# A change to a kernel

A Trainium2 kernel in raw Bass. Each change is traced through the code before it is run; then its result is given, and at the end why.

## The inputs

From the reference program:

~~~python
D_MODEL = 1024
BATCH = 1
SEQ = 1024
DEPTH = 1
DEC_BATCH = 8
DEC_SEQ = 4
PAST_LEN = 2048
PAGE_SIZE = 128
HEAD_DIM = 64
MIX_WIDTH = D_MODEL
DIFF_HEADS = MIX_WIDTH // (4 * HEAD_DIM)
DIFF_WIDTH = DIFF_HEADS * 2 * HEAD_DIM
DIL_WIDTH = MIX_WIDTH - DIFF_WIDTH
DIL_HEADS = DIL_WIDTH // HEAD_DIM
DIL_CONFIGS = ((128, 1), (512, 4), (2048, 16))
MAX_WINDOW = max(w for w, _ in DIL_CONFIGS)
PROJ_WIDTH = 3 * DIFF_WIDTH + 3 * DIL_WIDTH
ROPE_THETA = 10000.0
ATTN_SCALE = HEAD_DIM ** -0.5
Q_BLOCK = 128
N_KEYS = 128
N_EXPERTS = N_KEYS * N_KEYS
PEER_HEADS = 8
PEER_QDIM = 256
PEER_TOPK = 16
PEER_BLOCK = 128
NORM_EPS = 1e-6
SUBLN_EPS = 1e-5
NEG_INF = -1e30
kernel_name = "hymba_diffattn_dilated_peer_adaln_step"
_drawn_inputs = setup_inputs
def setup_inputs(seed: int = 0) -> dict:
    key = jax.random.key(seed)
    ks = jax.random.split(key, 24)
    f32 = jnp.float32
    n_pages = PAST_LEN // PAGE_SIZE
    n_used = DEC_BATCH * n_pages
    n_pool = n_used + max(1, n_used // 4)
    win_buf = min(MAX_WINDOW, PAST_LEN)
    def nrm(k, shape, s=1.0):
        return jax.random.normal(k, shape, f32) * s
    page_table = jax.random.permutation(ks[6], n_pool)[:n_used].reshape(DEC_BATCH, n_pages).astype(jnp.int32)
    return {
        "x_prompt": nrm(ks[0], (BATCH, SEQ, D_MODEL)),
        "x_sample": nrm(ks[1], (DEC_BATCH, DEC_SEQ, D_MODEL)),
        "cache_k_diff": nrm(ks[2], (DEPTH, n_pool, PAGE_SIZE, DIFF_HEADS, 2 * HEAD_DIM)),
        "cache_v_diff": nrm(ks[3], (DEPTH, n_pool, PAGE_SIZE, DIFF_HEADS, 2 * HEAD_DIM)),
        "state_k_win": nrm(ks[4], (DEPTH, DEC_BATCH, win_buf, DIL_HEADS, HEAD_DIM)),
        "state_v_win": nrm(ks[5], (DEPTH, DEC_BATCH, win_buf, DIL_HEADS, HEAD_DIM)),
        "page_table": page_table,
        "c_prompt": nrm(ks[7], (BATCH, D_MODEL)),
        "c_sample": nrm(ks[8], (DEC_BATCH, D_MODEL)),
        "ada_w": nrm(ks[9], (DEPTH, D_MODEL, 6 * D_MODEL), D_MODEL ** -0.5),
        "ada_b": nrm(ks[10], (DEPTH, 6 * D_MODEL), 0.01),
        "norm_attn_g": 1.0 + nrm(ks[11], (DEPTH, D_MODEL), 0.01),
        "norm_ffn_g": 1.0 + nrm(ks[12], (DEPTH, D_MODEL), 0.01),
        "w_in": nrm(ks[13], (DEPTH, D_MODEL, PROJ_WIDTH), D_MODEL ** -0.5),
        "w_o": nrm(ks[14], (DEPTH, MIX_WIDTH, D_MODEL), MIX_WIDTH ** -0.5),
        "diff_lambda": nrm(ks[15], (DEPTH, 4, HEAD_DIM), 0.1),
        "diff_subln_g": 1.0 + nrm(ks[16], (DEPTH, 2 * HEAD_DIM), 0.01),
        "peer_wq": nrm(ks[17], (DEPTH, D_MODEL, PEER_HEADS * PEER_QDIM), D_MODEL ** -0.5),
        "peer_keys": nrm(ks[18], (DEPTH, PEER_HEADS, 2, N_KEYS, PEER_QDIM // 2), (PEER_QDIM // 2) ** -0.5),
        "peer_u": nrm(ks[19], (DEPTH, N_EXPERTS, D_MODEL), D_MODEL ** -0.5),
        "peer_v": nrm(ks[20], (DEPTH, N_EXPERTS, D_MODEL), PEER_HEADS ** -0.5),
        "final_norm_g": 1.0 + nrm(ks[21], (D_MODEL,), 0.01),
    }
def setup_inputs(seed=0):
    import zlib
    import numpy as np
    out = dict(_drawn_inputs(seed))
    spreads = {}
    factors = {'ada_b': 3.217,
     'norm_attn_g': 6.442,
     'norm_ffn_g': 23.991,
     'diff_subln_g': 38.915,
     'final_norm_g': 29.862}
    for name, (base, spread) in spreads.items():
        noise = np.random.default_rng([zlib.crc32(name.encode()), seed]).standard_normal(out[name].shape)
        drawn = base * np.exp(spread * noise) if base else spread * noise
        out[name] = __import__('jax').numpy.asarray(drawn.astype(out[name].dtype))
    for name, factor in factors.items():
        out[name] = (out[name] * factor).astype(out[name].dtype)
    return out
~~~

## The kernel

This version passes the check below. Parts that the changes do not touch are left out, as marked.

~~~python
import math
from contextlib import ExitStack
import concourse.bass as bass
import numpy as np
from concourse import mybir
ACT = mybir.ActivationFunctionType
ALU = mybir.AluOpType
AX = mybir.AxisListType
F32 = mybir.dt.float32
F32R = mybir.dt.float32r
U32 = mybir.dt.uint32
I32 = mybir.dt.int32
ds = bass.ds
P = 128
D = 1024
KC = D // P
TP = 1024
NT = TP // P
NSEQ, SQ = 8, 4
TS = NSEQ * SQ
T = TP + TS
GROUP = 512
PROJ = 6 * GROUP
HD = 64
CH = GROUP // P
PAST = 2048
PAGES = PAST // P
NCOND = 1 + NSEQ
# ... lines 29 to 33 left out
NK = 128
PH = 8
TOPK = 16
NHC = 2 * PH
SHIFT1, SCALE1, GATE1, SHIFT2, SCALE2, GATE2 = range(6)
ND = 5
DT = ND * P
NBD, WD = 2, DT // 2
GTK = T - DT
GP = NT - ND
# ... lines 44 to 61 left out
def host_tables():
    half = HD // 2
# ... lines 64 to 75 left out
    row, part = np.arange(P) % SQ, np.arange(P) // TS
    keys = part[:, None] * (PAST // (P // TS)) + np.arange(PAST // (P // TS))[None, :]
    late = np.where(part[:, None] == P // TS - 1, PAST + np.arange(SQ)[None, :], 4 * PAST)
# ... lines 79 to 82 left out
    return {
# ... lines 84 to 88 left out
        "t_gsel": np.tile(np.eye(TS, dtype=np.float32), (P // TS, 1)),
# ... lines 90 to 93 left out
def project(nc, io, keep):
    ORDER = (5, 4, 2, 1, 0, 3)
    ROPE = (4, 1, 0, 3)
    UNITS = 6 * (NT + 1)
    BANKS = 4
    RAW = 3
    HALF = KC // 2
# ... lines 101 to 107 stand in the diff
        def sb(name, shape, dt=F32):
            return ctx.enter_context(nc.sbuf_tensor(name, shape, dt))
        xT = keep.OT
        hi = sb("p_hi", [P, KC, T], F32R)
        lo = sb("p_lo", [P, KC, T], F32R)
        whi = sb("p_whi", [P, 2, KC, GROUP], F32R)
        wlo = sb("p_wlo", [P, 2, KC, GROUP], F32R)
        raw = sb("p_raw", [P, RAW, HALF * GROUP])
        work = sb("p_work", [P, 2, T])
        rstd = sb("p_rstd", [P, T])
        cT = sb("p_cT", [P, KC, NCOND])
# ... lines 119 to 131 stand in the diff
        rope = room[:, (RING + 2) * GROUP:(RING + 2) * GROUP + (NT + 1) * 2 * HD].rearrange("p (i n) -> p i n", n=2 * HD)
        pj = ctx.enter_context(nc.psum_tensor("p_pj", [P, BANKS, GROUP], F32))
        pT = ctx.enter_context(nc.psum_tensor("p_pT", [P, 512], F32))
        pM = ctx.enter_context(nc.psum_tensor("p_pM", [P, GROUP], F32))
        pX = ctx.enter_context(nc.psum_tensor("p_pX", [P, CH, P], F32))
        small_in = nc.alloc_semaphore("p_small_in")
        rope_in = nc.alloc_semaphore("p_rope_in")
        x_in = [nc.alloc_semaphore(f"p_x_in{k}") for k in range(KC)]
        raw_in = [nc.alloc_semaphore(f"p_raw_in{u}") for u in range(RAW)]
# ... lines 141 to 156 left out
        whi_done = nc.alloc_semaphore("p_whi_done")
        wlo_done = nc.alloc_semaphore("p_wlo_done")
        h_done = nc.alloc_semaphore("p_h_done")
        hi_done = nc.alloc_semaphore("p_hi_done")
        lo_done = nc.alloc_semaphore("p_lo_done")
        late_done = nc.alloc_semaphore("p_late_done")
# ... lines 163 to 168 stand in the diff
        stored = [nc.alloc_semaphore(f"p_stored{u}") for u in range(RING)]
        tail = nc.alloc_semaphore("p_tail")
        dve = Steps(nc, "p_dve")
        ks = {1: "k_diff", 2: "v_diff", 4: "k_win", 5: "v_win"}
        loads = [("w", n) for n in range(2)]
        for phase in range(PHASES):
            loads += [("ada", KC * phase + k) for k in range(KC)] + [("w", 2 * phase + 2 + n) for n in range(2)]
        loads += [("w", n) for n in range(2 * PHASES + 2, 12)]
        place = {what: n for n, what in enumerate(loads)}
        def own_of(n):
            return slice(CUT * n, CUT * (n + 1))
        def group(n):
            return ORDER[n // (NT + 1)]
        def tile(n):
            return n % (NT + 1)
        def part(n):
# ... lines 185 to 190 stand in the diff
            return n + 1 - ropes(n)
        with nc.Block() as block:
            @block.sync
            def _(sp):
                def wait_slot(n):
                    if n >= RAW:
                        kind, m = loads[n - RAW]
                        if kind == "ada":
# ... lines 199 to 204 stand in the diff
                    g, half = ORDER[m // 2], m % 2
                    rows_of = io["w_in"][0, half * HALF * P:(half + 1) * HALF * P, g * GROUP:(g + 1) * GROUP]
                    sp.dma_start(raw[:, n % RAW].rearrange("p (k n) -> p k n", k=HALF),
                                 rows_of.rearrange("(k p) n -> p k n", p=P)).then_inc(raw_in[n % RAW], 16)
                def load_ada(m):
                    n = place["ada", m]
                    wait_slot(n)
                    phase, k = m // KC, m % KC
                    sp.dma_start(raw[:, n % RAW], io["ada_w"][0, k * P:(k + 1) * P, phase * BLOCKS * P:(phase + 1) * BLOCKS * P]
                                 ).then_inc(raw_in[n % RAW], 16)
# ... lines 215 to 233 left out
                sp.dma_start(names[0:NMOD, :], io["ada_b"][0].rearrange("(k p) -> k p", p=P)).then_inc(small_in, 16)
                for n, g in enumerate(("norm_attn_g", "norm_ffn_g")):
                    sp.dma_start(names[NMOD + n * KC:NMOD + (n + 1) * KC, :],
                                 io[g][0].rearrange("(k p) -> k p", p=P)).then_inc(small_in, 16)
                sp.dma_start(names[NMOD + 2 * KC:NMOD + 3 * KC, :],
                             io["final_norm_g"].rearrange("(k p) -> k p", p=P)).then_inc(small_in, 16)
                sp.dma_start(names[NMOD + 3 * KC:NMOD + 3 * KC + 1, :], io["diff_subln_g"]).then_inc(small_in, 16)
                sp.dma_start(lam, io["diff_lambda"]).then_inc(small_in, 16)
# ... lines 242 to 247 stand in the diff
                    load_w(m)
                for m in range(KC):
                    load_ada(m)
# ... lines 251 to 256 stand in the diff
                for n in range(UNITS):
# ... lines 258 to 264 stand in the diff
                    for gi in range(3, 6):
                        if n in range((NT + 1) * (gi - 1) + 2, (NT + 1) * (gi - 1) + 4):
                            load_w(2 * gi + n - (NT + 1) * (gi - 1) - 2)
                    store(n)
                    if n == 2 * (NT + 1) + RING:
                        for m, name in ((NT, "v_win_sample"), (2 * NT + 1, "k_win_sample")):
                            sp.wait_ge(stored[m % RING], 16 * transfers(m))
# ... lines 272 to 279 left out
            def _(act):
                def split_w(m):
                    n = place["w", m]
                    act.wait_ge(raw_in[n % RAW], 16 * (n // RAW) + 16)
                    gi, half = m // 2, m % 2
                    if gi >= 2:
                        act.wait_ge(proj_done, (NT + 1) * (gi - 1))
                    nc.scalar.activation(whi[:, gi % 2, half * HALF:(half + 1) * HALF],
                                         raw[:, n % RAW].rearrange("p (k n) -> p k n", k=HALF), ACT.Copy).then_inc(whi_done, 1)
                def row(phase):
# ... lines 290 to 293 left out
                    nc.scalar.activation(mrow[:], pM[:], ACT.Copy).then_inc(row_out, 1)
                act.wait_ge(small_in, 16 * NSMALL)
# ... lines 296 to 298 left out
                act.wait_ge(turned, 1)
                for k in range(KC):
                    act.wait_ge(x_in[k], 16)
# ... lines 302 to 313 stand in the diff
                        nc.scalar.activation(hi[:, k, own], work[:, k % 2, own], ACT.Identity,
# ... lines 315 to 323 stand in the diff
                            act.wait_ge(stored[n % RING], 16 * transfers(n - RING))
                        nc.scalar.activation(rows[part(n), n % RING], pj[part(n), n % BANKS], ACT.Copy).then_inc(v_rows, 1)
                    for phase in range(1, PHASES):
                        if n == ADA_AT[phase] + KC:
                            row(phase)
# ... lines 329 to 332 left out
            def _(pe):
                def chunk(m):
# ... lines 335 to 339 left out
                    for j in range(4):
                        mm = nc.tensor.matmul(pM[32 * j:32 * j + NCOND, :], cT[:, k, :],
                                              raw[:, n % RAW, j * GROUP:(j + 1) * GROUP], start=(k == 0),
                                              stop=(k == KC - 1), skip_group_check=True)
                    mm.then_inc(ada_used, 1)
                def turn_row(phase):
                    pe.wait_ge(row_out, phase + 1)
                    if phase:
                        pe.wait_ge(mod_out, phase)
# ... lines 349 to 354 stand in the diff
                        pe.wait_ge(wlo_done, 2 * gi + 2)
                    if n >= BANKS:
                        if group(n - BANKS) in ROPE:
                            pe.wait_ge(rope_read, ropes(n - BANKS))
                        else:
# ... lines 360 to 365 stand in the diff
                            pe.wait_ge(lo_done, KC * (i // 4) + k + 1)
                        if gi == 0 and i == NT and k == 0:
                            pe.wait_ge(late_lo, 1)
                        mm = split_product(nc, pj[:, n % BANKS], hi[:, k, cols], lo[:, k, cols], whi[:, gi % 2, k],
                                           wlo[:, gi % 2, k], k == 0, k == KC - 1)
                    mm.then_inc(proj_done, 1)
# ... lines 372 to 381 left out
                for k in range(KC):
                    pe.wait_ge(squared, k + 1)
                    for b in range(NBK):
                        mm = nc.tensor.matmul(pj[:, b, 0:W], keep.ones[:], work[:, k % 2, b * W:(b + 1) * W],
                                              start=(k == 0), stop=(k == KC - 1), skip_group_check=True)
                    mm.then_inc(summed, 1)
                for m in range(KC):
                    chunk(m)
# ... lines 390 to 395 stand in the diff
                        if n == ADA_AT[phase] + KC:
                            turn_row(phase)
            @block.vector
            def _(v):
                def params(phase):
                    v.wait_ge(row_turned, phase + 1)
# ... lines 402 to 470 left out
                nc.vector.tensor_copy(cT[:], pT[:, 0:KC * NCOND].rearrange("p (k s) -> p k s", k=KC)).then_inc(turned_out, 1)
                nc.vector.tensor_copy(keep.param[:], pT[:, 128:128 + NMOD + 3 * KC + 1]).then_inc(turned_out, 1)
                v.wait_ge(lam_all, 1)
                step(v, dve, nc.vector.tensor_copy(keep.neglam[:], pT[:, 256:257]))
# ... lines 475 to 480 stand in the diff
                v.wait_ge(root_done, 1)
                step(v, dve, nc.vector.reciprocal(rstd[:], rstd[:]))
# ... lines 483 to 500 left out
            def _(pool):
                def low_w(m):
                    n = place["w", m]
                    pool.wait_ge(whi_done, m + 1)
                    gi, half = m // 2, m % 2
# ... lines 506 to 513 stand in the diff
WIN_SHARE = (PAST - SQ) // WIN_SHARES
assert WIN_SHARES * WIN_SHARE == PAST - SQ
def copy_window(eng, io, t, j):
# ... lines 517 to 525 left out
def prompt_attn(nc, io, keep):
    NB = NT
# ... lines 528 to 530 left out
    BANKS = 2
    with ExitStack() as ctx:
        def sb(name, shape, dt=F32):
            return ctx.enter_context(nc.sbuf_tensor(name, shape, dt))
# ... lines 535 to 538 left out
        S = sb("a_S", [P, LEAD, 2, TP])
        A = sb("a_A", [P, 2, 2, TP])
        AT = sb("a_AT", [P, 2, 2, NB, P])
# ... lines 542 to 545 left out
        pS = ctx.enter_context(nc.psum_tensor("a_pS", [P, 2, TP], F32))
        pT = ctx.enter_context(nc.psum_tensor("a_pT", [P, BANKS, 4, P], F32))
        pO = ctx.enter_context(nc.psum_tensor("a_pO", [P, 2, 512], F32))
# ... lines 549 to 558 left out
        mixed = nc.alloc_semaphore("a_mixed")
# ... lines 560 to 577 left out
        with nc.Block() as block:
# ... lines 579 to 595 left out
            def _(pe):
# ... lines 597 to 607 left out
                def scores(t):
# ... lines 609 to 614 left out
                    for c0 in range(0, w, 512):
                        c1 = min(w, c0 + 512)
                        for s in range(2):
                            rows = slice(HD * s, HD * s + HD)
                            mm = nc.tensor.matmul(pS[:, s, c0:c1], qkT[rows, j % 2, 0, i * P:(i + 1) * P],
# ... lines 620 to 631 left out
                def mix(t):
# ... lines 633 to 638 left out
                    for k in range(i + 1):
                        if units(j) == 1:
                            mm = nc.tensor.matmul(pO[:, t % 2, 0:P], vv[:, j % 2, k], AT[:, t % 2, 0, k], start=(k == 0),
                                                  stop=(k == i))
                        else:
                            for s in range(2):
                                rows = slice(HD * s, HD * s + HD)
                                mm = nc.tensor.matmul(pO[rows, t % 2, 0:P], vv[:, j % 2, k, rows], AT[:, t % 2, s, k],
# ... lines 647 to 749 left out
W = T // NBK
# ... lines 751 to 753 left out
def sample_attn(nc, io, keep):
    R = 2 * CH * SQ
# ... lines 756 to 761 left out
        def sb(name, shape, dt=F32):
            return ctx.enter_context(nc.sbuf_tensor(name, shape, dt))
        bias = sb("s_bias", [P, 2, SW])
        gsel = sb("s_gsel", [P, R])
# ... lines 766 to 770 left out
        S = sb("s_S", [P, SW])
# ... lines 772 to 788 left out
        pT = pR[:, 2].rearrange("p (q n) -> p q n", q=PB)
# ... lines 790 to 792 left out
        small_in = nc.alloc_semaphore("s_small_in")
# ... lines 794 to 984 left out
    BANKS = 4
# ... lines 986 to 989 left out
        def sb(name, shape, dt=F32):
            return ctx.enter_context(nc.sbuf_tensor(name, shape, dt))
        whi = sb("o_whi", [P, KC, KC, P], F32R)
        wlo = sb("o_wlo", [P, KC, KC, P], F32R)
        raw = sb("o_raw", [P, 2, KC, P])
        sq = sb("o_sq", [P, 2, WIDE])
        part = sb("o_part", [P, 2, WIDE])
        hg = sb("o_hg", [P, 2, OWN])
        rstd = sb("o_rstd", [P, WIDE])
        late = sb("o_late", [P, KC, TS])
# ... lines 1000 to 1004 left out
        pj = ctx.enter_context(nc.psum_tensor("o_pj", [P, BANKS, 512], F32))
# ... lines 1006 to 1017 left out
        whi_done = nc.alloc_semaphore("o_whi_done")
        wlo_done = nc.alloc_semaphore("o_wlo_done")
# ... lines 1020 to 1088 left out
                def split_w(n):
                    act.wait_ge(wo_in[n % 2], 16 * (n // 2) + 16)
                    nc.scalar.activation(whi[:, n], raw[:, n % 2], ACT.Copy).then_inc(whi_done, 1)
# ... lines 1092 to 1156 left out
                def low_w(n):
                    pool.wait_ge(whi_done, n + 1)
                    nc.gpsimd.tensor_tensor(wlo[:, n], raw[:, n % 2], whi[:, n], ALU.subtract).then_inc(wlo_done, 1)
# ... lines 1160 to 1314 left out
def peer_route(nc, io, keep):
    HALF = P // 2
    GT = 4
    SLOTS = 4
# ... lines 1319 to 1321 left out
    NGT = P // GT
    GROUPS = NGT // 2
    ORDER = list(range(ND)) + [NT] + list(range(ND, NT))
# ... lines 1325 to 1332 left out
    WIDE = (GTK, DT)
# ... lines 1334 to 1336 left out
    with ExitStack() as ctx:
        def sb(name, shape, dt=F32):
            return ctx.enter_context(nc.sbuf_tensor(name, shape, dt))
# ... lines 1340 to 1348 left out
        place = sb("r_place", [P, PH, TOPK], U32)
        part = sb("r_part", [P, 4, PH * TOPK], U32)
# ... lines 1351 to 1366 left out
        S = spare[:, at0 + 2 * DT:at0 + 4 * DT].rearrange("p (u i n) -> p u i n", u=2, i=ND)
# ... lines 1368 to 1374 left out
        pS = ctx.enter_context(nc.psum_tensor("q_pS", [P, 3, 4, NK], F32))
        pq = pG[:].rearrange("p s t n -> p s (t n)").rearrange("p (u b) n -> p u b n", u=2)
        EARLY = NQ
# ... lines 1378 to 1380 left out
        uu = nc.alloc_sbuf_tensor_at("r_u", [P, 2, KC, P], F32, offset=keep.g_at)[:]
        kept_turned = nc.alloc_sbuf_tensor_at("r_kept", [P, ND - 2, 3 * P], F32, offset=keep.g_at + 4 * 2 * D)[:]
        pout = nc.alloc_sbuf_tensor_at("r_pout", [P, 2, DT], F32, offset=keep.g_at + 4 * KC * GTK)[:]
        uh, ul = wh, wl
        pa = pS[:, 0:2].rearrange("p u t n -> p u (t n)")
        wq_in = [nc.alloc_semaphore(f"q_wq_in{u}") for u in range(2)]
        u_in = [nc.alloc_semaphore(f"r_u_in{u}") for u in range(2)]
        uh_done = nc.alloc_semaphore("r_uh_done")
        ul_done = nc.alloc_semaphore("r_ul_done")
# ... lines 1390 to 1431 left out
        def half_at(n):
            return next(g for g in range(ND * NGT) if made_by(g) >= PER_HALF * (n + 1))
        with nc.Block() as block:
            @block.sync
            def _(sp):
# ... lines 1437 to 1461 left out
                def load_u(e):
                    if e >= 2:
                        sp.wait_ge(ul_done, e - 1)
                    sp.dma_start(uu[:, e % 2], io["peer_ut"][CQ * e]).then_inc(u_in[e % 2], 16)
                def store_p(e):
                    sp.wait_ge(p_out, NBD * e + NBD)
                    sp.dma_start(io["s_p"][e], pout[:, e % 2]).then_inc(p_stored[e % 2], 16)
                load(0)
                sp.wait_ge(queried, 2 * NHC)
                for e in range(2):
                    load_u(e)
                for done in range(ND * NGT):
                    for n in range(1, LATE):
# ... lines 1475 to 1488 stand in the diff
            def _(v):
                def rows(i, g):
                    pickT = pickTs[:, i % 2]
                    v.wait_ge(pick_out, i + 1)
                    if NGT * i + g >= SLOTS:
                        v.wait_ge(spread, NGT * i + g - SLOTS + 1)
# ... lines 1495 to 1710 left out
                def split_u(e):
                    act.wait_ge(u_in[e % 2], 16 * (e // 2) + 16)
                    if e >= 2:
                        act.wait_ge(dotted, NBD * (e - 2) + NBD)
                    nc.scalar.activation(uh[:, e % 2], uu[:, e % 2], ACT.Copy).then_inc(uh_done, 1)
# ... lines 1716 to 1760 left out
            def _(pool):
# ... lines 1762 to 1769 left out
                def low_u(e):
                    pool.wait_ge(uh_done, e + 1)
                    nc.gpsimd.tensor_tensor(ul[:, e % 2], uu[:, e % 2], uh[:, e % 2], ALU.subtract).then_inc(ul_done, 1)
                for i in range(ND):
                    pickT = pickTs[:, i % 2]
                    pool.wait_ge(pick_out, i + 1)
                    for q in range(NGT // SLOTS):
                        g0 = SLOTS * q
                        done = NGT * i + g0
# ... lines 1779 to 1801 left out
            def _(pe):
                def queries(x):
# ... lines 1804 to 1807 left out
                    if x >= NHC:
                        for k in range(KC):
                            mm = split_product(nc, pq[:, u, 0, 0:GTK], wh[:, u, k], wl[:, u, k], keep.hi_g[:, k],
                                               keep.lo_g[:, k], k == 0, k == KC - 1)
                    else:
                        for b in range(NBD):
                            cols = slice(b * WD, (b + 1) * WD)
                            for k in range(KC):
                                mm = split_product(nc, pq[:, u, b, 0:WD], wh[:, u, k], wl[:, u, k], keep.hi_d[:, k, cols],
                                                   keep.lo_d[:, k, cols], k == 0, k == KC - 1)
                    mm.then_inc(queried, 1)
                def scores(x):
# ... lines 1820 to 1825 left out
                    for i in range(ND if x < NHC else GP + 1):
                        w = P if x < NHC or i < GP else TS
                        mm = nc.tensor.matmul(pS[0:w, u if i < 4 else 2, i % 4], qT[:, u, i * P:i * P + w], keysT[:, c],
# ... lines 1829 to 1866 left out
                for i in range(ND):
                    for g in range(NGT):
                        u, done = g % SLOTS, NGT * i + g
# ... lines 1870 to 1884 left out
                        if i == 0 and g == 2 * SLOTS:
                            pe.wait_ge(pick_out, 1)
                            turn(ND - 1)
CQ = 4
NQ = NK // CQ
# ... lines 1890 to 1902 stand in the diff
        act_out = sb("e_act", [P, 2, WD])
        dots = sb("e_dots", [P, RING])
        gel = sb("e_gel", [P, RING])
        wts = sb("e_wts", [P, RING])
        vh = sb("e_vh", [P, CQ, D], F32R)
        vl = sb("e_vl", [P, CQ, D], F32R)
        ph = sb("e_ph", [P, CQ, DT], F32R)
        pl = sb("e_pl", [P, CQ, DT], F32R)
        uv = sb("e_uv", [P, RING, 2 * D])
        G = keep.rest[:, 0:4 * DT].rearrange("p (u h n) -> p u h n", u=2, h=2 * ND)
# ... lines 1913 to 1925 stand in the diff
        early_in = nc.alloc_semaphore("e_early_in")
        h_in = nc.alloc_semaphore("e_h_in")
        uh_done = nc.alloc_semaphore("e_uh_done")
        ul_done = nc.alloc_semaphore("e_ul_done")
# ... lines 1930 to 1938 left out
        h_ready = nc.alloc_semaphore("e_h_ready")
# ... lines 1940 to 1942 left out
        row_added = nc.alloc_semaphore("e_row_added")
        grow_done = nc.alloc_semaphore("e_grow_done")
        grow_out = nc.alloc_semaphore("e_grow_out")
        held = nc.alloc_semaphore("e_held")
        uview = io["peer_ut"]
        vview = io["peer_uv"].rearrange("(c e) d -> c e d", e=NK)[:, :, D:2 * D]
# ... lines 1949 to 1955 stand in the diff
        def dots_of(j):
            return None if j and j % 2 == 0 else (j + 1) // 2 if j + 1 < 2 * STEPS else None
# ... lines 1958 to 1962 left out
        def tile_of(s):
            return min(s // P, GP)
        def first_of(s):
            return s % P == 0 and s // P <= GP
        def last_of(s):
            return s == STEPS - 1 or (s % P == P - 1 and s // P < GP)
        with nc.Block() as block:
            @block.sync
# ... lines 1971 to 1985 stand in the diff
                    sp.dma_start(G[:, q], gview[ds(2 * i + c // 2, 1)].rearrange("a p n t -> (a p) n t")).then_inc(g_in[q], 16)
                def load_v(i, c):
                    sp.wait_ge(vl_done, CQ * i + c - 1)
                    sp.dma_start(vv[:, c % 2], row(vview, CQ * i + c)).then_inc(v_in[c % 2], 16)
# ... lines 1990 to 2012 stand in the diff
            def _(pe):
                pe.sem_inc(p_done, 2)
                pe.sem_inc(added, SUMS)
                def dot(i, half, c):
                    u = (UQ * half + c - 1) % 2
                    pe.wait_ge(uh_done, UQ * i + c)
# ... lines 2019 to 2054 left out
                with pe.Fori(0, NQ // 2) as j:
                    for half in range(2):
                        for c in range(1, CQ):
                            dot(2 * j + half, half, c)
                        out(2 * j + half)
# ... lines 2060 to 2069 stand in the diff
                        act.wait_ge(summed, OUTS * (c // CQ))
                    nc.scalar.activation(vh[:, c % CQ], vv[:, c % 2], ACT.Copy).then_inc(vh_done, 1)
                def gelus(i, m):
                    n = DOTS * i + m
                    c, b = m // NBD, m % NBD
# ... lines 2075 to 2084 left out
                    if i:
                        act.wait_ge(summed, OUTS * i)
                    nc.scalar.activation(ph[:, c, b * WD:(b + 1) * WD], act_out[:, m % 2], ACT.Copy).then_inc(ph_done, 1)
                def h_load(t):
                    act.dma_start(hrow, io["s_h"][t]).then_inc(h_in, 16)
# ... lines 2090 to 2098 stand in the diff
                    nc.scalar.activation(gel[:, r], dots[:, r], ACT.Gelu).then_inc(row_gelu, 1)
                    act.wait_ge(row_gelu, s + 1)
                    nc.scalar.activation(wts[:, r], gel[:, r], ACT.Copy, scale=keep.g_w[:, s:s + 1]).then_inc(row_weighed, 1)
                def gathers(i, slot):
                    for j in share(slot):
                        s = dots_of(NR * i + j)
                        if s is not None:
# ... lines 2106 to 2122 stand in the diff
                    act.wait_ge(keep.g_stored[n], 16 * ND)
                h_load(0)
                h_copy(0)
                for i in range(NQ):
                    for m in range(DOTS):
                        gelus(i, m)
                        if m in V_AT:
# ... lines 2130 to 2137 stand in the diff
            def _(v):
                def row_dot(s):
                    r = s % RING
                    v.wait_ge(uv_in[r], 16 * (s // RING) + 16)
                    if first_of(s):
                        v.wait_ge(h_ready, tile_of(s) + 1)
# ... lines 2144 to 2190 left out
                for i in range(NQ):
                    for m in range(DOTS):
                        weigh(i, m)
                    for n in range(OUTS):
                        add(i, n)
                        gathers(i, share(DOTS + n))
            @block.gpsimd
# ... lines 2198 to 2204 stand in the diff
                def low_p(i, m):
                    n, c, b = DOTS * i + m, m // NBD, m % NBD
                    cols = slice(b * WD, (b + 1) * WD)
                    pool.wait_ge(ph_done, n + 1)
                    nc.gpsimd.tensor_tensor(pl[:, c, cols], act_out[:, m % 2], ph[:, c, cols], ALU.subtract).then_inc(pl_done, 1)
# ... lines 2210 to 2228 left out
                for i in range(NQ):
                    for m in range(DOTS):
                        if m == 3:
                            low_u(UQ * i + 2)
                        if m in V_AT:
                            low_v(CQ * i + V_AT.index(m))
# ... lines 2235 to 2242 stand in the diff
        def sb(name, shape, dt=F32):
            return ctx.enter_context(nc.sbuf_tensor(name, shape, dt))
        xT = sb("f_xT", [P, KC, T])
# ... lines 2246 to 2250 left out
        gsel = sb("f_gsel", [P, TS])
# ... lines 2252 to 2372 left out
    before = nc.snapshot_sems()
# ... lines 2374 to 2376 left out
def build(nc, io):
    keep = Keep()
    with ExitStack() as ctx:
        def sb(name, shape, dt=F32):
            return ctx.enter_context(nc.sbuf_tensor(name, shape, dt))
# ... lines 2382 to 2410 left out
        with ExitStack() as few:
            keep.g_at = nc.sbuf_base
            keep.hi_g = few.enter_context(nc.sbuf_tensor("k_hi_g", [P, KC, GTK], F32R))
# ... lines 2414 to 2446 left out
    io = {name: nc.dram_tensor(name, a.shape, mybir.dt.from_np(a.dtype), kind="ExternalInput").ap()
          for name, a in arrays.items()}
    for name, shape in OUTPUTS.items():
        io[name] = nc.dram_tensor(name, shape, F32, kind="ExternalOutput").ap()
    for name, shape in SCRATCH.items():
        io[name] = nc.dram_tensor(name, shape, F32).ap()
# ... lines 2453 to 2455 left out
~~~

## The check

Each version is built for the chip and then run in the instruction-level simulator with its race detector on. The run must end, and the outputs must be finite and agree with the reference within bounds. A version can fail by a data race, a semaphore race, a deadlock, NaN or inf, wrong values, a read of memory that it has not written, or a refusal by the build. The simulator fills memory that was never written with NaN and refuses most reads of bytes that still belong to an earlier tile.

## Change 1, to the kernel above

~~~diff
--- before.py
+++ after.py
@@ -101,7 +101,8 @@
     PHASES = 3
     BLOCKS = NMOD // PHASES
     CUT = 4 * P
-    NSMALL = 11
+    NSMALL = 12
+    SIDE = 2
     ADA_AT = {1: 2, 2: 13}
     RING = 8
     with ExitStack() as ctx:
@@ -119,13 +120,14 @@
         gs1 = sb("p_gs1", [P, KC, NCOND])
         names = sb("p_names", [P, P])
         mrow = sb("p_mrow", [P, GROUP])
-        late = mrow[:, 0:KC * TS].rearrange("p (k t) -> p k t", k=KC)
         lsum = sb("p_lsum", [1, 2])
         lexp = sb("p_lexp", [1, 2])
         ldiff = sb("p_ldiff", [1, 1])
         crow, csilu = (work[0:NCOND, u, 0:D] for u in range(2))
         lam = mrow[0:1, 0:4 * HD].rearrange("p (n e) -> p n e", n=4)
         lprod = mrow[0:1, 4 * HD:5 * HD]
+        gsel = sb("p_gsel", [P, TS])
+        late = sb("p_late", [P, KC, TS])[:]
         room = xT[:].rearrange("p k t -> p (k t)")
         rows = room[:, 0:RING * GROUP].rearrange("p (b n) -> p b n", b=RING)
         tA, tB = (room[:, (RING + u) * GROUP:(RING + u + 1) * GROUP] for u in range(2))
@@ -163,6 +165,8 @@
         late_hi = nc.alloc_semaphore("p_late_hi")
         late_lo = nc.alloc_semaphore("p_late_lo")
         proj_done = nc.alloc_semaphore("p_proj_done")
+        side_read = nc.alloc_semaphore("p_side_read")
+        side_out = nc.alloc_semaphore("p_side_out")
         rope_read = nc.alloc_semaphore("p_rope_read")
         rope_rows = nc.alloc_semaphore("p_rope_rows")
         v_rows = nc.alloc_semaphore("p_v_rows")
@@ -185,6 +189,9 @@
             return slice(0, P) if tile(n) < NT else slice(P - TS, P)
         def transfers(n):
             return sum(1 + (group(m) in ks and (tile(m) < NT or group(m) < 3)) for m in range(n % RING, n + 1, RING))
+        def side_half(n):
+            m = n - (NT + 1) * (SIDE - 1) - 3
+            return 2 * (m // (NT + 1)) + m % (NT + 1) if m >= 0 and m % (NT + 1) < 2 and m // (NT + 1) < 6 - SIDE else None
         def ropes(n):
             return sum(group(m) in ROPE for m in range(n + 1))
         def plains(n):
@@ -199,6 +206,8 @@
                             sp.wait_ge(ada_used, m + 1)
                         else:
                             sp.wait_ge(wlo_done, m + 1)
+                            if m >= 2 * SIDE:
+                                sp.wait_ge(side_read, m - 2 * SIDE + 1)
                 def load_w(m):
                     n = place["w", m]
                     wait_slot(n)
@@ -242,6 +251,7 @@
                 sp.dma_start(keep.ident[:], io["t_ident"]).then_inc(small_in, 16)
                 sp.dma_start(keep.iota[:], io["t_iota"]).then_inc(small_in, 16)
                 sp.dma_start(keep.halves[:], io["t_halves"]).then_inc(small_in, 16)
+                sp.dma_start(gsel[:], io["t_gsel"]).then_inc(small_in, 16)
                 for k in range(KC):
                     sp.dma_start(xT[:, k], io["x_t"][:, k]).then_inc(x_in[k], 16)
                 for m in range(2):
@@ -251,6 +261,7 @@
                 for m in range(2, 4):
                     load_w(m)
                 load_ada(KC)
+                load_ada(KC + 1)
                 sp.wait_ge(late_lo, 1)
                 sp.dma_start(rope[:, 0:NT], io["t_rope"][0:TP].rearrange("(i p) n -> p i n", p=P)).then_inc(rope_in, 16)
                 sp.dma_start(rope[P - TS:P, NT], io["t_rope"][TP:T]).then_inc(rope_in, 16)
@@ -258,7 +269,7 @@
                     for phase in range(1, PHASES):
                         if n == ADA_AT[phase] - 2 and phase > 1:
                             load_ada(KC * phase)
-                        if n in range(ADA_AT[phase] - 1, ADA_AT[phase] + KC - 2):
+                        if n in range(ADA_AT[phase] - (phase > 1), ADA_AT[phase] + KC - 2):
                             load_ada(KC * phase + 2 + n - ADA_AT[phase])
                     if n in range(ADA_AT[1] + KC - 2, ADA_AT[1] + KC):
                         load_w(4 + n - ADA_AT[1] - KC + 2)
@@ -302,12 +313,15 @@
                     if k >= 2:
                         act.wait_ge(summed, k - 1)
                     nc.scalar.activation(work[:, k % 2], xT[:, k], ACT.Square).then_inc(squared, 1)
-                    if k in (5, 7):
-                        split_w(k // 6)
+                    if k in (4, 5):
+                        split_w(k - 4)
                 act.wait_ge(mean_done, 1)
                 nc.scalar.activation(rstd[:], rstd[:], ACT.Sqrt).then_inc(root_done, 1)
                 row(0)
+                split_w(2)
                 for n in range(2):
+                    if n:
+                        split_w(3)
                     own = own_of(n)
                     for k in range(KC):
                         act.wait_ge(h_done, KC * n + k + 1)
@@ -315,9 +329,11 @@
                                              bias=keep.mod[:, SHIFT1 * KC + k, 0:1]).then_inc(hi_done, 1)
                 act.wait_ge(late_done, 1)
                 nc.scalar.activation(hi[:, :, TP:T], late, ACT.Copy).then_inc(late_hi, 1)
-                for m in range(2, 4):
-                    split_w(m)
                 for n in range(UNITS):
+                    if n and side_half(n - 1) is not None and side_half(n - 1) % 2:
+                        g = side_half(n - 1) // 2
+                        act.wait_ge(side_read, 2 * g + 2)
+                        nc.scalar.activation(work[:, g % 2, 0:GROUP], pT[:], ACT.Copy).then_inc(side_out, 1)
                     if group(n) not in ROPE:
                         act.wait_ge(proj_done, n + 1)
                         if n >= RING:
@@ -349,6 +365,16 @@
                     for c in range(CH):
                         tr = nc.tensor.transpose(pX[:, c], mrow[:, c * P:(c + 1) * P], keep.ident[:])
                     tr.then_inc(row_turned, 1)
+                def side(m):
+                    n = place["w", 2 * SIDE + m]
+                    pe.wait_ge(raw_in[n % RAW], 16 * (n // RAW) + 16)
+                    if m % 2 == 0 and m:
+                        pe.wait_ge(side_out, m // 2)
+                    for j in range(4):
+                        mm = nc.tensor.matmul(pT[TS * j:TS * (j + 1), :], late[:, HALF * (m % 2) + j],
+                                              raw[:, n % RAW, j * GROUP:(j + 1) * GROUP], start=(m % 2 == 0),
+                                              stop=(m % 2 == 1), skip_group_check=True)
+                    mm.then_inc(side_read, 1)
                 def unit(n):
                     gi, i = n // (NT + 1), tile(n)
                     if i == 0:
@@ -360,6 +386,12 @@
                             pe.wait_ge(v_rows, plains(n - BANKS))
                     elif n == 0:
                         pe.wait_ge(mean_done, 1)
+                    if i == NT and gi >= SIDE:
+                        g = gi - SIDE
+                        pe.wait_ge(side_out, g + 1)
+                        nc.tensor.matmul(pj[part(n), n % BANKS], gsel[:], work[:, g % 2, 0:GROUP], start=True, stop=True
+                                         ).then_inc(proj_done, 1)
+                        return
                     cols = slice(i * P, (i + 1) * P) if i < NT else slice(T - P, T)
                     for k in range(KC):
                         if gi == 0 and i in (0, 4):
@@ -390,6 +422,8 @@
                 turn_row(0)
                 for n in range(UNITS):
                     unit(n)
+                    if side_half(n) is not None:
+                        side(side_half(n))
                     for phase in range(1, PHASES):
                         if n in range(ADA_AT[phase], ADA_AT[phase] + KC):
                             chunk(KC * phase + n - ADA_AT[phase])
@@ -475,6 +509,11 @@
                 nc.vector.memset(keep.sign[:, 1:2], 1.0)
                 step(v, dve, nc.vector.tensor_tensor(keep.sign[:, 0:1], keep.halves[:, 1:2], keep.neglam[:], ALU.mult))
                 nc.vector.tensor_tensor(keep.sign[:, 0:1], keep.sign[:, 0:1], keep.halves[:, 0:1], ALU.add)
+                for m in range(2):
+                    v.wait_ge(whi_done, m + 1)
+                    nc.vector.tensor_tensor(wlo[:, 0, m * HALF:(m + 1) * HALF],
+                                            raw[:, place["w", m]].rearrange("p (k n) -> p k n", k=HALF),
+                                            whi[:, 0, m * HALF:(m + 1) * HALF], ALU.subtract).then_inc(wlo_done, 1)
                 v.wait_ge(summed, KC)
                 nc.vector.tensor_scalar(rstd[:].rearrange("p (b w) -> p b w", b=NBK), pj[:, 0:NBK, 0:W], 1.0 / D, EPS,
                                         ALU.mult, ALU.add).then_inc(mean_done, 1)
@@ -506,8 +545,7 @@
                     ks_of = slice(half * HALF, (half + 1) * HALF)
                     nc.gpsimd.tensor_tensor(wlo[:, gi % 2, ks_of], raw[:, n % RAW].rearrange("p (k n) -> p k n", k=HALF),
                                             whi[:, gi % 2, ks_of], ALU.subtract).then_inc(wlo_done, 1)
-                for m in range(2):
-                    low_w(m)
+                pool.wait_ge(wlo_done, 2)
                 for m in range(2, 12):
                     low_w(m)
 WIN_SHARES = 28
@@ -1475,14 +1513,15 @@
                         if done == rows_before(SPOTS * (n - 1)) + OPENS:
                             load(n)
                     for e in range(EARLY):
-                        if done == half_at(NBD * e + 1):
-                            if e + 2 < EARLY:
-                                load_u(e + 2)
-                            if e:
-                                store_p(e - 1)
+                        if e >= 2 and done == (half_at(NBD * (e - 4) + 1) + SLOTS + 1 if e >= 4 else 2 * SLOTS + e):
+                            load_u(e)
+                        if done == half_at(NBD * e + 1) + 2:
+                            store_p(e)
                     if done % GROUPS == GROUPS - 1:
                         store(done // NGT, done % NGT // GROUPS)
-                store_p(EARLY - 1)
+                for e in range(EARLY):
+                    if half_at(NBD * e + 1) + 2 >= ND * NGT:
+                        store_p(e)
                 for u in range(2):
                     sp.wait_ge(p_stored[u], 16 * (EARLY // 2))
             @block.vector
@@ -1890,13 +1929,13 @@
 DOTS = CQ * NBD
 UQ = CQ - 1
 OUTS = NBD * KC
-RING = 4
+RING = 5
 SUMS = 2
 def peer_experts(nc, io, keep):
     with ExitStack() as ctx:
         def sb(name, shape, dt=F32):
             return ctx.enter_context(nc.sbuf_tensor(name, shape, dt))
-        uu = sb("e_u", [P, 2, KC, P])
+        uu = sb("e_u", [P, KC, P])
         vv = sb("e_v", [P, 2, D])
         uh = sb("e_uh", [P, 2, KC, P], F32R)
         ul = sb("e_ul", [P, 2, KC, P], F32R)
@@ -1913,13 +1952,13 @@
         Gt = G.rearrange("p u h (c t) -> p u h c t", c=2)
         early = keep.rest[:, 4 * DT:5 * DT]
         hrow = sb("e_hrow", [P, D])[:]
-        grow = sb("e_grow", [P, D])[:]
+        grow = hrow
         acc = keep.acc
         pa = ctx.enter_context(nc.psum_tensor("e_pa", [P, 2, 512], F32))
         po = ctx.enter_context(nc.psum_tensor("e_po", [P, SUMS, 512], F32))
         pY = ctx.enter_context(nc.psum_tensor("e_pY", [P, D], F32))
         h = ctx.enter_context(nc.psum_tensor("e_h", [P, D], F32))
-        u_in = [nc.alloc_semaphore(f"e_u_in{u}") for u in range(2)]
+        u_in = nc.alloc_semaphore("e_u_in")
         v_in = [nc.alloc_semaphore(f"e_v_in{u}") for u in range(2)]
         g_in = [nc.alloc_semaphore(f"e_g_in{u}") for u in range(2)]
         uv_in = [nc.alloc_semaphore(f"e_uv_in{u}") for u in range(RING)]
@@ -1949,7 +1988,7 @@
         V_AT = (1, 2, 4, 5)
         NR = 2 * STEPS // NQ
         assert NR * NQ == 2 * STEPS
-        BESIDE = (2, 2, 2, 1, 2, 1, 1, 0) + (0,) + (1,) * (OUTS - 1)
+        BESIDE = (1, 2, 2, 2, 2, 2, 1, 0) + 2 * ((0,) + (1,) * (OUTS // 2 - 1))
         assert len(BESIDE) == DOTS + OUTS and sum(BESIDE) == NR
         def share(slot):
             return range(sum(BESIDE[:slot]), sum(BESIDE[:slot + 1]))
@@ -1971,15 +2010,17 @@
             def _(sp):
                 for u in range(2):
                     sp.dma_start(vv[:, u], vview[u]).then_inc(v_in[u], 16)
+                for c in range(1, UQ):
+                    sp.wait_ge(ul_done, c)
+                    sp.dma_start(uu[:], uview[1 + c]).then_inc(u_in, 16)
                 for n in range(2):
                     sp.wait_ge(keep.g_stored[n], 16 * ND)
                 for u in range(2):
                     sp.dma_start(G[:, u], gview[u]).then_inc(g_in[u], 16)
-                def load_u(i, half, c):
-                    sp.wait_ge(ul_done, UQ * i + c - 1)
-                    u = (UQ * half + c) % 2
-                    sp.dma_start(uu[:, u], uview[ds(CQ * i + CQ * (c // UQ) + 1 + c % UQ, 1)].rearrange("a p k e -> (a p) k e")
-                                 ).then_inc(u_in[u], 16)
+                def load_u(i, c):
+                    sp.wait_ge(ul_done, UQ * i + c)
+                    sp.dma_start(uu[:], uview[ds(CQ * i + CQ * (c // UQ) + 1 + c % UQ, 1)].rearrange("a p k e -> (a p) k e")
+                                 ).then_inc(u_in, 16)
                 def load_g(i, c):
                     sp.wait_ge(p_done, NBD * (CQ * i + c - 2) + 2)
                     q = c % CQ // 2
@@ -1990,23 +2031,20 @@
                 def load_early(i):
                     sp.wait_ge(p_done, DOTS * i + NBD + 2)
                     sp.dma_start(early, io["s_p"][ds(i + 1, 1)].rearrange("a p t -> (a p) t")).then_inc(early_in, 16)
-                def quad(i, half):
-                    load_u(i, half, UQ)
+                def quad(i):
+                    load_early(i)
                     load_v(i, 2)
-                    load_early(i)
                     load_v(i, 3)
-                    load_u(i, half, UQ + 1)
                     load_g(i, 4)
+                    load_u(i, UQ)
                     load_v(i, 4)
                     load_v(i, 5)
                     load_g(i, 6)
-                    load_u(i, half, UQ + 2)
+                    load_u(i, UQ + 1)
+                    load_u(i, UQ + 2)
                 sp.dma_start(early, io["s_p"][0]).then_inc(early_in, 16)
-                load_u(0, 0, 2)
-                with sp.Fori(0, NQ // 2 - 1) as j:
-                    for half in range(2):
-                        quad(2 * j + half, half)
-                quad(NQ - 2, 0)
+                with sp.Fori(0, NQ - 1) as i:
+                    quad(i)
                 for c in (2, 3):
                     load_v(NQ - 1, c)
             @block.tensor
@@ -2060,10 +2098,10 @@
             @block.scalar
             def _(act):
                 def split_u(c):
-                    act.wait_ge(u_in[c % 2], 16 * (c // 2) + 16)
+                    act.wait_ge(u_in, 16 * c + 16)
                     if c >= 2:
                         act.wait_ge(dotted, NBD * (c - 2) + NBD)
-                    nc.scalar.activation(uh[:, c % 2], uu[:, c % 2], ACT.Copy).then_inc(uh_done, 1)
+                    nc.scalar.activation(uh[:, c % 2], uu[:], ACT.Copy).then_inc(uh_done, 1)
                 def split_v(c):
                     act.wait_ge(v_in[c % 2], 16 * (c // 2) + 16)
                     if c >= CQ:
@@ -2090,9 +2128,9 @@
                 def h_copy(t):
                     act.wait_ge(h_in, 16 * t + 16)
                     nc.scalar.activation(h[:], hrow, ACT.Copy).then_inc(h_ready, 1)
-                    if t < GP:
-                        act.wait_ge(h_ready, t + 1)
-                        h_load(t + 1)
+                    if t == 0:
+                        act.wait_ge(h_ready, 1)
+                        h_load(1)
                 def weigh(s):
                     r = slice(s % RING, s % RING + 1)
                     act.wait_ge(row_dotted, s + 1)
@@ -2106,17 +2144,21 @@
                             weigh(s)
                             if last_of(s) and s < STEPS - 1:
                                 h_copy(tile_of(s) + 1)
+                            if s % P == 8 and 0 < tile_of(s) < GP:
+                                act.wait_ge(grow_out, 16 * tile_of(s))
+                                h_load(tile_of(s) + 1)
                         s = sums_of(NR * i + j)
                         if s is not None and last_of(s):
                             t = tile_of(s)
                             act.wait_ge(row_added, s + 1)
-                            if t:
+                            if t < GP:
+                                act.wait_ge(h_ready, t + 2)
+                            else:
                                 act.wait_ge(grow_out, 16 * t)
                             nc.scalar.activation(grow, pY[:], ACT.Copy).then_inc(grow_done, 1)
                             act.wait_ge(grow_done, t + 1)
                             act.dma_start(io["s_go"][t], grow).then_inc(grow_out, 16)
-                act.dma_start(uu[:, 0], uview[1]).then_inc(u_in[0], 16)
-                act.dma_start(uu[:, 1], uview[2]).then_inc(u_in[1], 16)
+                act.dma_start(uu[:], uview[1]).then_inc(u_in, 16)
                 split_u(0)
                 split_u(1)
                 for n in range(2):
@@ -2130,8 +2172,8 @@
                             split_v(CQ * i + V_AT.index(m))
                         gathers(i, m)
                     for n in range(OUTS):
-                        if n in (0, 2) and i + 1 < NQ:
-                            split_u(UQ * (i + 1) + n // 2)
+                        if n in (0, 6) and i + 1 < NQ:
+                            split_u(UQ * (i + 1) + n // 6)
                         gathers(i, DOTS + n)
                 act.wait_ge(grow_out, 16 * (GP + 1))
             @block.vector
@@ -2198,7 +2240,7 @@
             def _(pool):
                 def low_u(c):
                     pool.wait_ge(uh_done, c + 1)
-                    nc.gpsimd.tensor_tensor(ul[:, c % 2], uu[:, c % 2], uh[:, c % 2], ALU.subtract).then_inc(ul_done, 1)
+                    nc.gpsimd.tensor_tensor(ul[:, c % 2], uu[:], uh[:, c % 2], ALU.subtract).then_inc(ul_done, 1)
                 def low_v(c):
                     pool.wait_ge(vh_done, c + 1)
                     nc.gpsimd.tensor_tensor(vl[:, c % CQ], vv[:, c % 2], vh[:, c % CQ], ALU.subtract).then_inc(vl_done, 1)
@@ -2235,8 +2277,8 @@
                         low_p(i, m)
                         gathers(i, m)
                     for n in range(OUTS):
-                        if n in (0, 2) and i + 1 < NQ:
-                            low_u(UQ * (i + 1) + n // 2)
+                        if n in (0, 6) and i + 1 < NQ:
+                            low_u(UQ * (i + 1) + n // 6)
                         gathers(i, DOTS + n)
 def finish(nc, io, keep):
     with ExitStack() as ctx:
~~~

### Trace

1. Hunks in order.
   - `project` setup: NSMALL 12, SIDE 2, new `p_gsel` [128,32] and `p_late` [128,8,32] (late leaves `mrow`), new semaphores `side_read` and `side_out`, and `side_half`.
   - sp: `wait_slot` also waits on `side_read`, one more small DMA, `load_ada(KC + 1)` moved earlier.
   - ACT: `split_w` moved, a copy pT -> work.
   - PE: `side` and a gsel matmul for the last unit of gi >= 2.
   - DVE makes wlo 0 and 1; Pool only waits for them.
   - `peer_route`: new times for `load_u` and `store_p`.
   - `peer_experts`: RING 5, single `uu`, single `u_in`, `grow = hrow`, BESIDE, sp quad order, `split_u`/`low_u` at n = 0 and 6.

2. Which units run `side`? NT = 8, so m = n - 12, with m % 9 < 2 and m // 9 < 4. That gives n = 12,13 / 21,22 / 30,31 / 39,40, halves 0..7, and weights w4..w11, which are gi 2..5. The combining units are n = 26, 35, 44, 53.

3. Values. `raw` holds chunks k = 4*half + j at column j*512, and `late[:, HALF * (m % 2) + j]` picks the same k. Quadrant j of pT gets chunk j with start, then chunk 4+j without. A start clears only its own quadrant of the bank, as the Trainium skill's PSUM page states for a 32-row output, so the four groups do not disturb each other. pT is one 2 KiB bank. `t_gsel` is four stacked 32x32 identities, so the matmul sums the four quadrants into `pj[96:128]`, the rows `part(n)` names. Operands are fp32 throughout, as in `chunk`. The product is right.

4. Raw slots. Places: w0,1 = 0,1; ada0-7 = 2-9; w2,3 = 10,11; ada8-15 = 12-19; w4,5 = 20,21; ada16-23 = 22-29; w6..w11 = 30-35.
   - New `load_ada(9)` is place 13, after w2: it needs wlo_done 3, from `split_w(2)` after `row(0)`. Nothing there waits for the rope load.
   - The loop then issues ada10 at n = 2 through ada15 at n = 7, w4 at 8, w5 at 9, ada16 at 11, ada17 at 12. None is lost or doubled.

5. Does the `side_read` wait close a cycle? ada17 (sp n = 12) needs wlo_done 5 and side_read 1. PE gives the latter after unit 12, with w4 loaded at sp n = 8. ada18 (n = 13) needs side_read 2: side(1), w5 from sp n = 9. chunk(16), at PE n = 13, uses ada16, already there. Middle: w7 at sp n = 21 needs ada22 used (PE n = 19) and store(20). side(3) is at PE n = 22, and ACT waits for it only at its n = 23, after the copy for unit 20. Last: w11 at sp n = 39 needs wlo_done 9 and side_read 5, while side(7) is at PE n = 40. ACT's later split positions are left out, but w8 must already be split for PE unit 36. No cycle shows.

6. Reuse of pT and work. Could side(0) overwrite pT before DVE has read neglam? DVE's `mean_done` follows that stepped copy, and PE waits on mean_done at unit 0. side(2) waits `side_out` 1. ACT's write into `work[:, 0, 0:512]` at n = 14 waits side_read 2; PE had by then waited for every `lo_done` at tiles 0 and 4. The second write to half 0 (g = 2) waits side_read 6, after PE's unit 26 read it, and MATMULs complete in program order. Unit 26 waits side_out 1. Its early return lies below the bank waits, so pj is free.

7. `late` is read by `side` after PE's `pe.wait_ge(late_lo, 1)` at unit 8, and late is no longer under mrow when `row(1)` writes there. gsel is covered by small_in 16*12, which ACT awaits before everything PE later depends on.

8. wlo_done now has two incrementing engines. Pool's `pool.wait_ge(wlo_done, 2)` precedes its first increment, so counts 1, 2 are DVE's and 3.. are Pool's. DVE waits for whi_done 2, set by ACT at k = 5, which needs summed 4 from PE; none of these waits on DVE's later work. DVE's fp32 and F32R inputs and F32R output match the Pool form.

9. SBUF in project. hi + lo 67584, whi + wlo 65536, raw 24576, work 8448, rstd 4224, OT 33792 make 204160; cT, gs1, names, mrow add 3136; gsel and late 1152. That is 208448 plus the tiny tiles and the kept tables. The kept list is left out, against about 212992, so the total cannot be formed. It is a residual risk.

10. `peer_route`. load_u(2), (3) fall at 10 and 11, and load_u(e) at four chunks back plus 5, so each e is issued once if half_at(55)+5 is below 160, which suits 64 halves over 160 steps. Its wait `ul_done, e - 1` needs split e-2, whose own wait is dotted of e-4, matching the time chosen. store_p at half_at+2 is issued once, late ones after the loop. ACT's positions are left out, so a cycle through them cannot be excluded.

11. Single `uu`. ACT loads chunk 0; sp loads chunk 1 after ul_done 1, chunk 2 after ul_done 2, chunk 3i+c after ul_done 3i+c. ul_done implies that both ACT and Pool have read uu. u_in counts 16c+16 with only one load in flight, so no mixed count arises. Per quad: load_early awaits m = 0,1 only, while v2 is needed at m = 4; load_g(i, 6) awaits all weights; load_u(i, 4) follows Pool's n = 0, and load_u(i, 5) its n = 6. Trips 0..30 cover chunks through 95.

12. `grow = hrow`. Is h(t+1) lost? grow(t) waits h_ready t+2, set once h(t+1) has been copied out. h_load(t+1) at s % 128 == 8 waits grow_out 16t, and the sums lag by at most the five-slot ring, fewer than 8 steps, so that store is already issued. Loads: tiles 0, 1, then 2 at s = 136, 3 at s = 264. grow(3) waits grow_out 48. Every overlap is ordered.

13. BESIDE sums to 12 + 14 = 26 = 832/32, length 24. Space: uu -4096, grow -4096, uv +8192, about 12 bytes more for dots, gel, wts. The early writes (uu, vv, uh, ul) stay inside the range that the old layout wrote early.

14. No fault follows from the printed lines. The riskiest new access is ACT's grow write into hrow, closed by `act.wait_ge(h_ready, t + 2)`. Unseen split positions and the SBUF total keep a remainder for deadlock or refusal. The forecast is that it passes.

Verdict before the run: it passes the check (chance of passing: 73 in 100).

### Result

The version passed the check. It also gave the right result on a Trainium2 chip.

## Why change 1 passed

A near version failed with a data race:

~~~text
RaceCondition: Single-core race (core 0)
WRITE(e_hrow) without proper synchronization with prior op READ(e_hrow) that updates e_grow_out to 48, but this WRITE only waited on e_grow_out >= 32 since its last clear or decrement (185 increments before that are not counted). The prior op is SDMA packets on HWDGE queue of Activation (qActDynamicHW) engines 0,1,2,3,4,5,6,7,8,9,10,11,12,13,14,15 (#39 on engine 0).
[cut]
~~~

From that version to this one:

~~~diff
--- before.py
+++ after.py
@@ -2154,4 +2154,6 @@
                             if t < GP:
                                 act.wait_ge(h_ready, t + 2)
+                            else:
+                                act.wait_ge(grow_out, 16 * t)
                             nc.scalar.activation(grow, pY[:], ACT.Copy).then_inc(grow_done, 1)
                             act.wait_ge(grow_done, t + 1)
~~~

The weakest place is the merge `grow = hrow`: one buffer takes both the h rows arriving by DMA and the sums leaving by DMA.

For t = 0, 1, 2, `act.wait_ge(h_ready, t + 2)` orders the copy into `grow`. h(t+1) has been copied out by then, and for t = 1 and 2 its load was issued only after `act.wait_ge(grow_out, 16 * tile_of(s))`, which is 16 and 32. The store of tile t-1 has therefore finished reading.

GP is 3, so tile 3 has no h(4) load and nothing has waited for the third store. `else: act.wait_ge(grow_out, 16 * t)` supplies the wait for 48.

The near version lacks that branch. Its message says so exactly: a WRITE of `e_hrow` against a READ that raises `e_grow_out` to 48, with only >= 32 waited for. The READ raises `e_grow_out` for the third time, so it is the store of tile 2. The last h load, h(3), is issued at s = 264, before that store, so the only later WRITE of `e_hrow` is the tile 3 copy.

The deciding rule is on the skill's DMA page: only the full completion count tells that a DMA has finished. Issuing the store earlier from ACT does not hold back a later ACT instruction.

The trace in hindsight. The forecast was right. Step 12 decided it: it takes both `h_ready` t+2 and "grow(3) waits grow_out 48", the value in the near version's message.

Step 14 is false where it calls the grow write "closed by `act.wait_ge(h_ready, t + 2)`". That line runs only for t = 0 to 2; tile 3 is closed by the `else` wait of 48.

Recounted and correct: places 0 to 35, the side units, 208448 bytes, chunks through 95, BESIDE 12 + 14 = 26.

The pass settles the SBUF total of step 9 and the possible cycles of steps 5 and 10, which rested on left-out ACT positions. Step 12's lag of "fewer than 8 steps" rested on `sums_of`, which is left out.

To carry over. When a change lets an outgoing DMA buffer share bytes with an incoming one, check for each trip which wait covers the previous store. Check the last trip separately, where the load that carried that wait no longer happens.
